# A change to a kernel

A Trainium2 kernel in raw Bass for eight cores. Each change is traced through the code before it is run; then its result is given, and at the end why.

## The inputs

From the reference program:

~~~python
D_MODEL = 1024
BATCH = 4
SEQ = 8192
DEPTH = 1
MIX_WIDTH = D_MODEL
SSD_WIDTH = MIX_WIDTH // 2
SSD_HEAD_DIM = 64
SSD_HEADS = SSD_WIDTH // SSD_HEAD_DIM
SSD_GROUPS = 2
SSD_HEADS_PER_GROUP = SSD_HEADS // SSD_GROUPS
D_STATE = 128
CONV_K = 5
CHUNK = 128
ATTN_WIDTH = MIX_WIDTH - SSD_WIDTH
HEAD_DIM = 64
ATTN_HEADS = ATTN_WIDTH // HEAD_DIM
ATTN_KV_HEADS = 2
Q_PER_KV = ATTN_HEADS // ATTN_KV_HEADS
WINDOW = 128
BLOCK = 128
ROPE_DIMS = HEAD_DIM // 4
ROPE_THETA = 500000.0
D_FF = 2816
N_MOD = 9
EPS = 1e-6
DT_MIN = 0.001
DT_MAX = 0.1
A_MIN = 1.0
A_MAX = 16.0
CONV_DIM = SSD_WIDTH + 2 * SSD_GROUPS * D_STATE
N_DT = 2 * SSD_HEADS
KV_WIDTH = ATTN_KV_HEADS * HEAD_DIM
S_Z = SSD_WIDTH
S_XBC = S_Z + CONV_DIM
S_DT = S_XBC + N_DT
S_Q = S_DT + ATTN_WIDTH
S_K = S_Q + KV_WIDTH
IN_WIDTH = S_K + KV_WIDTH
def setup_inputs(seed: int = 0) -> dict:
    key = jax.random.key(seed)
    ks = jax.random.split(key, 24)
    f32 = jnp.float32
    L = DEPTH
    def nrm(k, shape, s):
        return jax.random.normal(k, shape, f32) * s
    x = nrm(ks[0], (BATCH, SEQ, D_MODEL), 1.0)
    c = nrm(ks[1], (BATCH, D_MODEL), 1.0)
    positions = jnp.tile(jnp.arange(SEQ, dtype=jnp.int32)[None, :], (BATCH, 1))
    w_ada = nrm(ks[2], (L, D_MODEL, N_MOD * D_MODEL), 0.5 * D_MODEL ** -0.5)
    b_ada = nrm(ks[3], (L, N_MOD * D_MODEL), 0.01)
    norm_ffn1 = 1.0 + nrm(ks[4], (L, D_MODEL), 0.01)
    ffn1_wg = nrm(ks[5], (L, D_MODEL, D_FF), D_MODEL ** -0.5)
    ffn1_wu = nrm(ks[6], (L, D_MODEL, D_FF), D_MODEL ** -0.5)
    ffn1_wd = nrm(ks[7], (L, D_FF, D_MODEL), D_FF ** -0.5)
    norm_mix = 1.0 + nrm(ks[8], (L, D_MODEL), 0.01)
    w_in = nrm(ks[9], (L, D_MODEL, IN_WIDTH), D_MODEL ** -0.5)
    conv_w = nrm(ks[10], (L, CONV_K, CONV_DIM), CONV_K ** -0.5)
    conv_b = nrm(ks[11], (L, CONV_DIM), 0.01)
    dt0 = jnp.exp(jax.random.uniform(ks[12], (L, 2, SSD_HEADS), f32, math.log(DT_MIN), math.log(DT_MAX)))
    dt_bias = dt0 + jnp.log(-jnp.expm1(-dt0))
    a_log = jnp.log(jax.random.uniform(ks[13], (L, 2, SSD_HEADS), f32, A_MIN, A_MAX))
    d_skip = 1.0 + nrm(ks[14], (L, SSD_HEADS), 0.01)
    ssd_norm_w = 1.0 + nrm(ks[15], (L, SSD_WIDTH), 0.01)
    q_norm_w = 1.0 + nrm(ks[16], (L, HEAD_DIM), 0.01)
    k_norm_w = 1.0 + nrm(ks[17], (L, HEAD_DIM), 0.01)
    sink_logit = nrm(ks[18], (L, ATTN_HEADS), 0.5)
    w_out = nrm(ks[19], (L, MIX_WIDTH, D_MODEL), MIX_WIDTH ** -0.5)
    norm_ffn2 = 1.0 + nrm(ks[20], (L, D_MODEL), 0.01)
    ffn2_wg = nrm(ks[21], (L, D_MODEL, D_FF), D_MODEL ** -0.5)
    ffn2_wu = nrm(ks[22], (L, D_MODEL, D_FF), D_MODEL ** -0.5)
    ffn2_wd = nrm(ks[23], (L, D_FF, D_MODEL), D_FF ** -0.5)
    return {"x": x, "c": c, "positions": positions, "w_ada": w_ada, "b_ada": b_ada,
            "norm_ffn1": norm_ffn1, "ffn1_wg": ffn1_wg, "ffn1_wu": ffn1_wu, "ffn1_wd": ffn1_wd,
            "norm_mix": norm_mix, "w_in": w_in, "conv_w": conv_w, "conv_b": conv_b,
            "dt_bias": dt_bias, "a_log": a_log, "d_skip": d_skip, "ssd_norm_w": ssd_norm_w,
            "q_norm_w": q_norm_w, "k_norm_w": k_norm_w, "sink_logit": sink_logit, "w_out": w_out,
            "norm_ffn2": norm_ffn2, "ffn2_wg": ffn2_wg, "ffn2_wu": ffn2_wu, "ffn2_wd": ffn2_wd}
~~~

## The kernel

This version passes the check below. Parts that the changes do not touch are left out, as marked.

~~~python
import math
import itertools
import numpy as np
from contextlib import ExitStack
import concourse.bass as bass
import concourse.mybir as mybir
from concourse.bass_utils import run_bass_kernel_spmd
F32 = mybir.dt.float32; BF16 = mybir.dt.bfloat16; I32 = mybir.dt.int32
AF = mybir.ActivationFunctionType; ALU = mybir.AluOpType; AX = mybir.AxisListType
D = 1024; KC = 8; FF = 2816; FC = 22; INW = 2320
EPS = 1e-6
NSMALL = 848
# ... lines 13 to 15 left out
    def __init__(self, sem, step, keys, earlier=None):
        self.sem = sem; self.step = step; self.earlier = earlier
        self.order = list(keys); self.n = 0
# ... lines 19 to 21 left out
    def at(self, key):
        return self.sem, self.value[key]
    def tick(self, key):
        assert self.order[self.n] == key, (self.order[self.n], key)
        assert self.earlier is None or self.earlier.n == len(self.earlier.order)
        self.n += 1
        return self.sem, self.step
# ... lines 29 to 31 left out
    def wait_ge(self, sem, v):
        if self.seen.get(sem.name, 0) < v:
            self.seen[sem.name] = v
            self.e.wait_ge(sem, v)
# ... lines 36 to 54 left out
def build(S, debug=False):
# ... lines 56 to 58 left out
    ext_in = lambda n, sh, dt=F32: nc.dram_tensor(n, sh, dt, kind="ExternalInput").ap()
    scr = lambda n, sh, dt: nc.dram_tensor(n, sh, dt, kind="Internal").ap()
    xT = ext_in("xT", [D, S]); small = ext_in("small", [128, NSMALL]); pos_in = ext_in("pos", [128, NCH], I32)
    w_ada = ext_in("w_ada", [D, 9 * D])
    wg_in = [ext_in("wg1", [D, FF]), ext_in("wg2", [D, FF])]
    wu_in = [ext_in("wu1", [D, FF]), ext_in("wu2", [D, FF])]
    wd_in = [ext_in("wd1", [FF, D]), ext_in("wd2", [FF, D])]
    w_in_d = ext_in("w_in", [D, INW]); w_out_d = ext_in("w_out", [D, D])
    outT = nc.dram_tensor("outT", [D, SH], F32, kind="ExternalOutput").ap()
    wgb = [scr(f"wgb{i}", [11, 128, KC * 256], BF16) for i in range(2)]
    wub = [scr(f"wub{i}", [11, 128, KC * 256], BF16) for i in range(2)]
    wdb = [scr(f"wdb{i}", [8, 128, FC * 128], BF16) for i in range(2)]
    winb = scr("winb", [8, 128, KC * 256], BF16); DGD = scr("DGD", [8, 128, 640], BF16)
# ... lines 72 to 77 left out
    wav = by_kc(w_ada); xTv = by_kc(xT); X1v = by_kc(X1); outv = by_kc(outT); winv = by_kc(w_in_d)
    svg = [w.rearrange("(kc p) (s f) -> s p kc f", p=128, f=256) for w in wg_in]
    svu = [w.rearrange("(kc p) (s f) -> s p kc f", p=128, f=256) for w in wu_in]
    svd = [w.rearrange("(fc p) (m c) -> m p fc c", p=128, c=128) for w in wd_in]
    order = list(range(NT3)) + [F0] + list(range(NT1 - 1, F0, -1))
# ... lines 83 to 89 left out
        T = order[i]
# ... lines 91 to 98 left out
    with es:
        C = lambda n, sh, dt=F32: sbuf(nc, es, n, sh, dt)
        sm = C("sm", [O_SNW])
        ones_bf = C("ones_bf", [128], BF16); ident = C("ident", [128], BF16)
        LEb = C("LEb", [128], BF16); GEb = C("GEb", [128], BF16); GTb = C("GTb", [128], BF16); LTb = C("LTb", [128], BF16)
        LEf = C("LEf", [128]); GEf = C("GEf", [128]); onesf = C("onesf", [128])
        NEGp = C("NEGp", [128], BF16); NEGn = C("NEGn", [128], BF16)
        cosT = C("cosT", [NH + 4, 8]); sinT = C("sinT", [NH + 4, 8])
# ... lines 107 to 128 stand in the diff
        dt0 = T("dt0", [4, 16]); dt1 = T("dt1", [4, 16]); dt2 = T("dt2", [4, 16]); dt3 = T("dt3", [4, 16]); cst = T("cst", [2, 64])
# ... lines 130 to 154 left out
        ps = [t[:, :] for t in pst]; psb = [t[:, :].bitcast(BF16) for t in pst]
        sem = lambda n: es.enter_context(nc.semaphore(n))
        def sig(name, keys, earlier=None):
            return Signal(earlier.sem if earlier else sem(name), 1, keys, earlier)
# ... lines 159 to 173 stand in the diff
        s_sqB = sig("sqB", [(i, k) for i in TI for k in range(2)]); s_ssB = sig("ssB", [(i, k) for i in TI for k in range(2)]); s_rsB = sig("rstdB", TI)
        norms = [("A", 0)] + [n for i in range(NT1 - 1) for n in ([("B", i - 1)] if i else []) + [("A", i + 1)]] + [("B", NT1 - 2), ("B", NT1 - 1)] + [("A", i) for i in range(NT1, NI)]
        scaled = [(k, i, kc) for k, i in norms for kc in range(8)]; nth = {k: n for n, k in enumerate(scaled)}
# ... lines 177 to 184 left out
        s_hist = sig("xpre_edge", range(-1, NT1))
# ... lines 186 to 209 left out
        def conv_range(i, cc):
            if i == NT1: return xe, 0, 0, 256
            if i == 0: return xpre, 0, 128, 384
# ... lines 213 to 218 stand in the diff
            e = q.e
            def bank(key):
                b = 5 + next(turn) % 3
                where[key] = b
                if b in freed: q.wait_ge(*freed[b])
                return b
            def norm_sum(sq, squared, summed, kind, i, k):
                q.wait_ge(*squared.at((i, k)))
                if k == 0 and 4 in freed: q.wait_ge(*freed[4])
                for j in range(4):
# ... lines 229 to 234 stand in the diff
                if is_far(i):
# ... lines 236 to 241 left out
                m.then_inc(*s_kv.tick((i, k))); freed[b] = s_kve.at((i, k))
            def xproj(i, cc):
# ... lines 244 to 247 left out
                m.then_inc(*s_xp.tick((i, cc))); freed[b] = s_xe.at((i, cc))
# ... lines 249 to 315 left out
            def pre(i):
                q_at = {17: 0, 21: 1, 25: 2, 29: 3}; z_at = {15: 0, 19: 1, 23: 2, 27: 3}
                for s in range(38):
                    if s == 0: norm_sum(sqB, s_sqB, s_ssB, "B", i, 1)
                    if s == 5:
                        kv(i, 0)
                        if not is_far(i): kv(i, 1)
                    if s == 6 and not is_far(i): kv(i, 2); kv(i, 3)
                    if 7 <= s < 7 + nblk(i): xproj(i, s - 7)
                    if 9 <= s < 9 + nblk(i): conv(i, s - 9)
                    if s == 11: dt_sums(i)
                    if s == 13 and not is_far(i): k_tr(i)
                    if is_own(i):
                        if s - 4 in q_at: q_tr(i, q_at[s - 4])
                        if s in z_at: zq(i, z_at[s], 4, s_z, s_sz)
                        if s in q_at: zq(i, q_at[s], 6, s_q, s_qe)
                    for n, (c, j) in enumerate(chunks(i)):
                        b = 18 + 5 * n
                        if s == b: transposes(i, c, j)
                        if c < NH:
                            if s == b: cb(i, c, j)
                            if s == b + 1: seg(c, 0); seg(c, 1)
                            if s == b + 3: y(c, j)
                            if s == b + 4: state(c, xwf, s_sf, "sf", s_hf.at(c))
                        if s == b + 4: state(c, xwb, s_sb, "sb", s_sbt.at(c) if c < NH + 3 else s_hbf.at(c))
                    yield
# ... lines 342 to 367 left out
            def y_tr(n):
# ... lines 369 to 371 left out
                m.then_inc(*s_yt3.tick(n)); freed[k] = s_ym.at(n)
            def out(i, m):
# ... lines 374 to 376 left out
                o.then_inc(*s_om.tick((i, m))); freed[k] = s_x2.at((i, m))
            def post(i):
                n0 = 3 + 4 * (i - NT1)
                for s in range(38):
                    for j in range(4):
# ... lines 382 to 384 left out
                            yb(n); score(n, 0)
# ... lines 386 to 404 stand in the diff
                    for _ in itertools.chain(pre(LASTF), end(), post(NT1)): pass
                side = pre(i - 1) if 0 < i < NT1 else post(i + 1) if NT1 <= i < NI - 1 else iter(())
                q.wait_ge(*s_un.at(("A", i, 7)))
                for s in range(11):
# ... lines 409 to 432 stand in the diff
                        o.then_inc(*s_d.tick((i, m, k)))
                        if k == 0 and i + 1 < NT1 and m in (1, 3): norm_sum(sqA, s_sqA, s_ssA, "A", i + 1, m // 2)
                        if k == 0 and i < NT1 and m == 6: norm_sum(sqB, s_sqB, s_ssB, "B", i, 0)
                        next(side, None)
        def act_program(q):
            e = q.e
            e_free = []
            def square(i, k, sq, xs_, signal):
                e.activation(out=sq, in_=xa[i % 2][:, 4 * k:4 * k + 4, :], func=AF.Square).then_inc(*signal.tick((i, k)))
# ... lines 442 to 445 left out
            def root(kind, i, summed, signal):
# ... lines 447 to 449 left out
                e.activation(out=rstd, in_=ps[4][:, 0:512], func=AF.Ln, scale=1.0 / D, bias=epsv).then_inc(*q.own()); q.sync()
# ... lines 451 to 490 left out
            def taps(w):
                e.dma_start(out=DG[w % 2], in_=DGD[cq[w][1]].rearrange("p (k n) -> p k n", n=128)).then_inc(*s_dg[w % 2].tick(cq[w]))
            def slab(w):
                i, k = WR[w]
                s = {0: 2, 1: 3, 2: 4, 3: 5, 4: 0, 5: 1, 6: 6, 7: 7}[k]
                e.dma_start(out=wr[w % 2], in_=winb[s].rearrange("p (kc n) -> p kc n", n=256)).then_inc(*s_wr[w % 2].tick(WR[w]))
# ... lines 497 to 537 left out
            def pre(i):
# ... lines 539 to 584 left out
            def ymT_out(i, n):
# ... lines 586 to 588 left out
                e.activation(out=ymT[:, :, cols], in_=psb[where["ytr", n]][:, 0:1024].rearrange("p (a b) -> p a b", b=128), func=AF.Copy).then_inc(*s_ym.tick(n))
            def post(i):
                n0 = 3 + 4 * (i - NT1)
                for s in range(38):
                    for j in range(4):
                        n = n0 + j
                        if s == 6 * j:
                            if j > 0: ymT_out(i, n - 1)
# ... lines 597 to 633 stand in the diff
                        if m == 0: q.wait_ge(*s_xl[(i + 1) % 2].at((i + 1, 3)))
# ... lines 635 to 642 left out
        def dve_program(q):
            e = q.e
            def step(i):
                i.then_inc(*q.own()); q.sync()
            def scale(kind, i, which, u, kcs):
                for kc in kcs:
                    n = nth[kind, i, kc]
                    q.wait_ge(*s_nt.at((kind, i, kc)))
                    e.tensor_scalar(out=u[:, kc, :], in0=nt[n % 2], scalar1=Am[:, which * 8 + kc:which * 8 + kc + 1], scalar2=Bm(which, kc), op0=ALU.mult, op1=ALU.add).then_inc(*s_un.tick((kind, i, kc)))
# ... lines 652 to 745 left out
            def pre(i):
                q_at = {17: 0, 21: 1, 25: 2, 29: 3}; z_at = {15: 0, 19: 1, 23: 2, 27: 3}
                for s in range(38):
                    if 2 <= s < 6:
                        if s == 2 and i > 0: q.wait_ge(*(s_q.at((i - 1, 3)) if is_own(i - 1) else s_xp.at((i - 1, nblk(i - 1) - 1))))
                        scale("B", i, 1, u2, (2 * s - 4, 2 * s - 3))
                    if s == 6: dt_neg(i)
                    if s == 8: dt_sum(i)
                    if not is_far(i):
                        if s == 9: q.wait_ge(*s_kve.at((i, 3))); rms(kf, kss, s_kvr, i)
                        if s == 11: k_rope(i)
                    if 9 <= s < 9 + nblk(i): gate_conv(i, s - 9)
                    if s == 12: w_diff(i)
                    if s == 13: tables(i)
                    if is_own(i):
                        if s in z_at: z_gate(i, z_at[s])
                        if s - 1 in q_at: k = q_at[s - 1]; q.wait_ge(*s_qe.at((i, k))); rms(qf, qss, s_qv, (i, k))
                        if s - 2 in q_at: q_rope(i, q_at[s - 2])
                    for n, (c, j) in enumerate(chunks(i)):
                        b = 18 + 5 * n
                        if c < NH:
                            if s == b: cb_mask(c)
                            if s == b + 1: decay(c, 0)
                            if s == b + 2: decay(c, 1)
                            if s == b + 3: y_sum(c)
                            if s == b + 4: hf_next(c)
                        elif c > NH + 2 and s == b + 4: hb_next(c)
                    yield
# ... lines 774 to 796 left out
            def resid(i, m):
                q.wait_ge(*s_xl[i % 2].at((i, 3))); q.wait_ge(*s_om.at((i, m)))
                e.scalar_tensor_tensor(out=xa[i % 2][:, m, :], in0=ps[where["om", i, m]][:, 0:512], scalar=Gm[:, 8 + m:9 + m], in1=xa[i % 2][:, m, :], op0=ALU.mult, op1=ALU.add).then_inc(*s_x2.tick((i, m)))
            def post(i):
                n0 = 3 + 4 * (i - NT1)
                for s in range(38):
                    for j in range(4):
                        n = n0 + j
                        if s == 6 * j + 1: y_add(n)
# ... lines 806 to 814 stand in the diff
                step(e.tensor_scalar(out=mf, in0=dif, scalar1=0.0, scalar2=None, op0=op)); step(e.tensor_copy(out=mb, in_=mf))
# ... lines 816 to 822 left out
            for j, (dst, shift) in enumerate(((kf1, 0.0), (kf2, math.pi / 2))):
# ... lines 824 to 827 left out
                e.tensor_scalar(out=dst, in0=dst, scalar1=3.1415925, scalar2=-3.1415925, op0=ALU.min, op1=ALU.max).then_inc(*s_kfr.tick(j))
# ... lines 829 to 835 left out
            e.tensor_copy(out=cvsb, in_=cvs).then_inc(*s_cvsb.tick(0))
# ... lines 837 to 839 left out
            step(e.tensor_scalar(out=dsk2, in0=sm[:, O_DSK:O_DSK + 8], scalar1=0.5, scalar2=None, op0=ALU.mult))
            step(e.tensor_scalar(out=cb2, in0=sm[:, O_CB:O_CB + 8], scalar1=0.5, scalar2=None, op0=ALU.mult))
# ... lines 842 to 859 stand in the diff
                    for _ in pre(LASTF): pass
                    for _ in end(): pass
# ... lines 862 to 880 stand in the diff
            def step(i):
                i.then_inc(*q.own()); q.sync()
            def by_rstd(kind, i, r, kcs):
                q.wait_ge(*(s_rsA if kind == "A" else s_rsB).at(i))
                for kc in kcs:
                    n = nth[kind, i, kc]
                    if n > 1: q.wait_ge(*s_un.at(scaled[n - 2]))
                    e.tensor_tensor(out=nt[n % 2], in0=xa[i % 2][:, kc, :], in1=r, op=ALU.mult).then_inc(*s_nt.tick((kind, i, kc)))
            def edge(i):
                q.wait_ge(*s_cv.at((i, nblk(i) - 1)))
                if i < NT3:
                    e.tensor_copy(out=xpre[:, :, 0:130], in_=xpre[:, :, 512:642]).then_inc(*s_hist.tick(i))
                elif i == NT3:
# ... lines 894 to 896 left out
                    e.memset(xpre[:, :, 512:514], 0.0).then_inc(*s_hist.tick(i))
# ... lines 898 to 925 left out
            def pre(i):
                q_at = {17: 0, 21: 1, 25: 2, 29: 3}
                for s in range(38):
                    if 2 <= s < 6: by_rstd("B", i, rstd, (2 * s - 4, 2 * s - 3))
                    if not is_far(i):
                        if s == 10: head_rstd(kss, s_kvr, i, s_kr)
                        if s == 14: eb_table(i)
                    if s == 9 + nblk(i): edge(i)
                    if is_own(i) and s - 1 in q_at: head_rstd(qss, s_qv, (i, q_at[s - 1]), s_qr)
                    for n, (c, j) in enumerate(chunks(i)):
                        b = 18 + 5 * n
                        if s == b - 1 and c < NH: q.wait_ge(*s_tab.at(i)); decay_in(c)
                        if s == b + 1: q.wait_ge(*s_tab.at(i)); weighted(c)
                    yield
# ... lines 940 to 945 left out
            def carry(n):
# ... lines 947 to 951 left out
                e.tensor_tensor(out=hb, in0=hb2, in1=sbl[p], op=ALU.add).then_inc(*s_hb.tick(n)); q.wait_ge(*s_hb.at(n))
            def y_rstd(n):
# ... lines 954 to 956 left out
                e.tensor_tensor(out=gss[:, 1:2], in0=gss[:, 1:2], in1=nhalf, op=ALU.pow).then_inc(*s_gr.tick(n)); q.wait_ge(*s_gr.at(n))
            def post(i):
                n0 = 3 + 4 * (i - NT1)
                for s in range(38):
                    for j in range(4):
# ... lines 962 to 965 left out
# ... lines 966 to 991 stand in the diff
# ... lines 992 to 994 left out
# ... lines 995 to 1002 stand in the diff
                        elif k is not None: cast_down(1, k - 11)
# ... lines 1004 to 1008 left out
        def sp_program(q):
# ... lines 1010 to 1014 left out
            def load_x(i, k):
                src = xTv if i < NT1 else X1v
                if i >= NT1: o = order.index(tile_of[i]); q.wait_ge(*s_xo[o % 2].at((o, 3)))
                e.dma_start(out=xa[i % 2][:, part(k), :], in_=src[:, part(k), tokens(i)]).then_inc(*s_xl[i % 2].tick((i, k)))
            def store_x(i, k):
# ... lines 1020 to 1025 stand in the diff
                for s in range(38):
                    if not is_far(i):
                        if s == 7:
                            q.wait_ge(*s_kve.at((i, 3)))
                            n = 4 if is_own(i) else 1
                            e.dma_start(out=VES[c0 + 1:c0 + 1 + n].rearrange("c p n -> p c n"), in_=vx[:, 0:n, :]).then_inc(*s_veo.tick(i))
# ... lines 1032 to 1069 left out
            def post(i):
# ... lines 1071 to 1086 stand in the diff
                    q.wait_ge(*s_hbf.at(NH + 3)); q.wait_ge(*s_hfb.at(NH - 1)); q.wait_ge(*s_veo.at(NT3)); q.wait_ge(*s_kto.at(NT3)); q.wait_ge(*s_ebo.at(NT3))
# ... lines 1088 to 1102 stand in the diff
                        if is_own(i - 1) or i > NT1: q.wait_ge(*s_xo[(i - 1) % 2].at((i - 1, 3)))
                        load_x(i + 1, s - 5)
                    next(beside, None); next(beside, None)
                for m in range(8):
# ... lines 1107 to 1113 stand in the diff
            for p in range(2): q.wait_ge(*s_xo[p].at(s_xo[p].order[-1]))
# ... lines 1115 to 1195 left out
~~~

## The check

Each version is built for the chip and then run in the instruction-level simulator with its race detector on. The run must end, and the outputs must be finite and agree with the reference within bounds. A version can fail by a data race, a semaphore race, a deadlock, NaN or inf, wrong values, a read of memory that it has not written, or a refusal by the build. The simulator fills memory that was never written with NaN and refuses most reads of bytes that still belong to an earlier tile.

## Change 1, to the kernel above

~~~diff
--- before.py
+++ after.py
@@ -107,22 +107,23 @@
         a_neg = C("a_neg", [16]); esink = C("esink", [8]); qw8 = C("qw8", [64]); dsk2 = C("dsk2", [8]); cb2 = C("cb2", [8])
         MKF = C("MKF", [128]); MKB = C("MKB", [128])
         hb = C("hb", [512]); hbb = C("hbb", [512], BF16)
-        modv = C("modv", [72]); Am = C("Am", [24]); Gm = C("Gm", [24]); nhalf = C("nhalf", [1]); epsv = C("epsv", [1])
+        modv = C("modv", [72]); Am = C("Am", [24]); Gm = C("Gm", [24]); nhalf = C("nhalf", [1]); cvsb = C("cvsb", [8], BF16); epsv = C("epsv", [1]); mark = C("mark", [1])
         Bm = lambda i, kc: modv[:, (3 * i) * 8 + kc:(3 * i) * 8 + kc + 1]
+        xa = [C(f"xa{i}", [KC, 512]) for i in range(2)]
+        sqA = C("sqA", [4, 512], BF16); sqB = C("sqB", [4, 512], BF16); u1 = C("u1", [KC, 512], BF16); h1 = C("h1", [FC, 512], BF16)
+        rstd = C("rstd", [512]); th = [C(f"th{i}", [512]) for i in range(2)]; nt = [C(f"nt{i}", [512]) for i in range(2)]
+        wg = [C(f"wgs{i}", [KC, 256], BF16) for i in range(2)]; wu = [C(f"wus{i}", [KC, 256], BF16) for i in range(2)]
+        wd = [C(f"wds{i}", [11, 128], BF16) for i in range(3)]
         e0 = ExitStack(); T = lambda n, sh, dt=F32: sbuf(nc, e0, n, sh, dt)
         dif = T("dif", [128]); GTf = T("GTf", [128]); LTf = T("LTf", [128]); identf = T("identf", [128])
         posi = T("posi", [NCH], I32); posf = T("posf", [NCH]); invf = T("invf", [8])
         ang = T("ang", [NH + 4, 8]); kf1 = T("kf1", [NH + 4, 8]); kf2 = T("kf2", [NH + 4, 8]); ki = T("ki", [NH + 4, 8], I32)
-        cvs = T("cvs", [8]); cvsb = T("cvsb", [8], BF16); DGs = T("DGs", [8, 5, 128], BF16); zt = T("zt", [256], BF16)
-        wab = [T(f"wab{i}", [KC, 1024]) for i in range(2)]; wbb = [T(f"wbb{i}", [KC, 1024], BF16) for i in range(2)]
+        cvs = T("cvs", [8]); DGs = T("DGs", [8, 5, 128], BF16); zt = T("zt", [256], BF16)
+        wab = [T(f"wab{i}", [KC, 256]) for i in range(3)]; wbb = [T(f"wbb{i}", [KC, 256], BF16) for i in range(2)]
+        w32 = [T(f"w32_{i}", [2048]) for i in range(4)]
         e0.close()
-        xa = [C(f"xa{i}", [KC, 512]) for i in range(2)]
-        sqA = C("sqA", [4, 512], BF16); u1 = C("u1", [KC, 512], BF16); h1 = C("h1", [FC, 512], BF16)
-        rstd = C("rstd", [512]); th = [C(f"th{i}", [512]) for i in range(2)]; nt = [C(f"nt{i}", [512]) for i in range(2)]
-        wg = [C(f"wgs{i}", [KC, 256], BF16) for i in range(2)]; wu = [C(f"wus{i}", [KC, 256], BF16) for i in range(2)]
-        wd = [C(f"wds{i}", [11, 128], BF16) for i in range(3)]
         e1 = ExitStack(); T = lambda n, sh, dt=F32: sbuf(nc, e1, n, sh, dt)
-        sqB = T("sqB", [4, 512], BF16); u2 = T("u2", [KC, 512], BF16)
+        u2 = T("u2", [KC, 512], BF16)
         wkv = T("wkv", [KC, 272], BF16); wr = [T(f"wr{i}", [KC, 256], BF16) for i in range(2)]; DG = [T(f"DG{i}", [5, 128], BF16) for i in range(2)]
         xpre = T("xpre", [8, 642], BF16); xe = T("xe", [6, 260], BF16); xc = T("xc", [8, 512], BF16)
         ct = T("ct", [512]); cv = T("cv", [512])
@@ -159,15 +160,17 @@
         dsig = lambda n, keys: Signal(sem(n), 16, keys)
         s_sm = dsig("sm_in", [0]); s_pos = dsig("pos_in", [0]); s_iota = sig("iota", [0]); s_kfr = sig("angle", [0, 1]); s_tab0 = sig("sincos", [0, 1])
         s_exps = sig("exps", [0, 1, 2]); s_cvsb = sig("cvsb", [0]); s_dgs = sig("taps", [0]); s_dgo = dsig("taps_out", [0]); s_zpo = dsig("zero_out", [0, 1])
-        s_wab = [dsig(f"wab_in{i}", range(i, 9, 2)) for i in range(2)]
-        s_wcd = sig("wada_cast_dve", range(9)); s_wca = sig("wada_cast_act", range(9)); s_mod = sig("mod_mm", range(9)); s_pre = sig("prepared", [0])
-        s_cg = dsig("gate_cast", range(22)); s_cu = dsig("up_cast", range(22)); s_cd = dsig("down_cast", range(16)); s_cw = dsig("win_cast", range(8)); s_wkv = dsig("kv_weights", [0])
+        s_wab = [dsig(f"wab_in{p}", range(p, 20, 3)) for p in range(3)]; s_wal = [dsig(f"wab_late{p}", range(20 + p, 36, 2)) for p in range(2)]
+        s_wcd = sig("wada_cast_dve", range(0, 36, 2)); s_wca = sig("wada_cast_act", range(1, 36, 2)); s_mod = sig("mod_mm", range(36)); s_mv = sig("mod_vec", range(4)); s_pre = sig("prepared", [0])
+        s_w32 = [dsig(f"w32_in{p}", range(p, 38, 4)) for p in range(4)]; s_32g = sig("gate_cast32", range(11)); s_32u = sig("up_cast32", range(11)); s_32d = sig("down_cast32", range(16))
+        s_guo = [dsig(f"gate_up_out{p}", [(s, k) for s in range(p, 11, 2) for k in range(2)]) for p in range(2)]; s_sd = [dsig(f"down_out{p}", range(p, 16, 3)) for p in range(3)]
+        s_cg = dsig("gate_cast", range(11, 22)); s_cu = dsig("up_cast", range(11, 22)); s_cd = dsig("down_cast", range(8, 16)); s_cw = dsig("win_cast", range(8)); s_wkv = dsig("kv_weights", [0])
         IT = range(NI)
         up = [(i, f) for i in IT for f in range(FC)]
         s_xl = [dsig(f"x_in{p}", [(i, k) for i in range(p, NI, 2) for k in range(4)]) for p in range(2)]
         s_xo = [dsig(f"x_out{p}", [(i, k) for i in range(p, NI, 2) if is_own(i) or i >= NT1 for k in range(4)]) for p in range(2)]
-        s_wg = [dsig(f"wg_in{p}", range(p, NI * 11, 2)) for p in range(2)]; s_wu = [dsig(f"wu_in{p}", range(p, NI * 11, 2)) for p in range(2)]
-        s_wd = [dsig(f"wd_in{p}", range(p, NI * 16, 3)) for p in range(3)]
+        s_wg = [dsig(f"wg_in{p}", range(11 + (p + 1) % 2, NI * 11, 2)) for p in range(2)]; s_wu = [dsig(f"wu_in{p}", range(11 + (p + 1) % 2, NI * 11, 2)) for p in range(2)]
+        s_wd = [dsig(f"wd_in{p}", [w for w in range(16, NI * 16) if w % 3 == p]) for p in range(3)]
         s_g = sig("gate_mm", up); s_u = sig("up_mm", up); s_th = sig("tanh", up); s_sg = sig("silu", up); s_h = sig("hidden", up)
         s_d = sig("down_mm", [(i, m, k) for i in IT for m in range(8) for k in range(2)]); s_x = sig("x_new", [(i, m) for i in IT for m in range(8)])
         s_sqA = sig("sqA", [(i, k) for i in IT for k in range(2)]); s_ssA = sig("ssA", [(i, k) for i in IT for k in range(2)]); s_rsA = sig("rstdA", IT)
@@ -213,6 +216,14 @@
             if is_own(i): return xpre, 0, 0, 512
             if i == NT3: return xpre, 0, 0, 512 if cc < 6 else 128
             return xpre, 126, 0, 384 if order[i] == NT1 - 1 else 512
+        h32 = h1.rearrange("p f n -> p (f n)").bitcast(F32)
+        def ada(k):
+            if k < 20: return wab[k % 3], wbb[k % 2]
+            o = (k % 2) * 2048
+            by = lambda a: a[:, o:o + 2048].rearrange("p (kc n) -> p kc n", n=256)
+            return by(h32), by(u1.rearrange("p kc n -> p (kc n)"))
+        ada_bank = lambda k: 7 if k < 8 else 6 if k < 12 else 5 if k < 20 else 0
+        ada_ready = lambda k: (s_wab[k % 3] if k < 20 else s_wal[k % 2]).at(k)
         q_cols = lambda ap: ap.rearrange("p (c h d) -> p c h d", h=4, d=64)
         half_of = lambda i: slice(4 * (order[i] % 2), 4 * (order[i] % 2) + 4)
         def pe_program(q):
@@ -229,6 +240,13 @@
                     m = e.matmul(ps[4][:, 0:512], ones_bf, sq[:, j, :], start=k == 0 and j == 0, stop=k == 1 and j == 3)
                 m.then_inc(*summed.tick((i, k)))
                 freed[4] = (s_rsA if kind == "A" else s_rsB).at(i)
+            def modulate(k):
+                w = ada(k)[1]; b = ada_bank(k)
+                q.wait_ge(*(s_wca if k % 2 else s_wcd).at(k))
+                for j in range(2):
+                    for kc in range(KC):
+                        m = e.matmul(ps[b][:, 2 * k + j:2 * k + j + 1], w[:, kc, j * 128:(j + 1) * 128], cvsb[:, kc:kc + 1], start=kc == 0, stop=kc == KC - 1)
+                m.then_inc(*s_mod.tick(k))
             def kv(i, k):
                 q.wait_ge(*s_wkv.at(0)); q.wait_ge(*s_un.at(("B", i, 7)))
                 b = bank(("kv", i, k))
@@ -386,19 +404,15 @@
                         if s == 6 * j + 1: score(n, 1)
                         if s == 6 * j + 2: score(n, 2)
                         if s == 6 * j + 4: pv(n, 0); pv(n, 1)
+                    if i == NT1 and 2 <= s < 18: modulate(18 + s)
                     if s == 25: y_tr(n0 + 3)
                     if 26 <= s < 30: out(i, 2 * s - 52); out(i, 2 * s - 51)
                     if s == 30: norm_sum(sqA, s_sqA, s_ssA, "A", i, 0)
                     if s == 32: norm_sum(sqA, s_sqA, s_ssA, "A", i, 1)
                     yield
+            freed[5] = s_mv.at(2); freed[6] = s_mv.at(1); freed[7] = s_mv.at(0)
             q.wait_ge(*s_cvsb.at(0))
-            for blk in range(9):
-                q.wait_ge(*s_wcd.at(blk)); q.wait_ge(*s_wca.at(blk))
-                for j in range(8):
-                    for kc in range(KC):
-                        m = e.matmul(ps[0][:, blk * 8 + j:blk * 8 + j + 1], wbb[blk % 2][:, kc, j * 128:(j + 1) * 128], cvsb[:, kc:kc + 1], start=kc == 0, stop=kc == KC - 1)
-                m.then_inc(*s_mod.tick(blk))
-            q.wait_ge(*s_pre.at(0))
+            for k in range(8): modulate(k)
             norm_sum(sqA, s_sqA, s_ssA, "A", 0, 0); norm_sum(sqA, s_sqA, s_ssA, "A", 0, 1)
             for i in IT:
                 if i == NT1:
@@ -409,24 +423,29 @@
                     w = i * 11 + s
                     for j in range(2):
                         f = 2 * s + j; k = i * FC + f; b = (f % 2) * 2
-                        q.wait_ge(*s_wg[w % 2].at(w))
+                        if i > 0: q.wait_ge(*s_wg[w % 2].at(w))
+                        else: q.wait_ge(*s_32g.at(s))
+                        if i == NT1 and f == 0: q.wait_ge(*s_mv.at(3))
                         if f > 1: q.wait_ge(*s_h.at((i, f - 2)))
                         elif i > 0: q.wait_ge(*s_x.at((i - 1, 4 + b)))
                         for kc in range(KC):
                             m = e.matmul(ps[b][:, 0:512], wg[w % 2][:, kc, j * 128:(j + 1) * 128], u1[:, kc, :], start=kc == 0, stop=kc == KC - 1)
                         m.then_inc(*s_g.tick((i, f)))
-                        q.wait_ge(*s_wu[w % 2].at(w))
+                        if i > 0: q.wait_ge(*s_wu[w % 2].at(w))
+                        else: q.wait_ge(*s_32u.at(s))
                         if f < 2 and i > 0: q.wait_ge(*s_x.at((i - 1, 5 + b)))
                         for kc in range(KC):
                             m = e.matmul(ps[b + 1][:, 0:512], wu[w % 2][:, kc, j * 128:(j + 1) * 128], u1[:, kc, :], start=kc == 0, stop=kc == KC - 1)
                         m.then_inc(*s_u.tick((i, f)))
+                        if i == 0 and 3 <= f < 15: modulate(5 + f)
                         next(side, None)
                 for m in range(8):
                     if m < 4: q.wait_ge(*s_h.at((i, 20 + m // 2)))
                     else: q.wait_ge(*s_x.at((i, m - 4)))
                     for k in range(2):
                         w = (i * 8 + m) * 2 + k
-                        q.wait_ge(*s_wd[w % 3].at(w))
+                        if i > 0: q.wait_ge(*s_wd[w % 3].at(w))
+                        else: q.wait_ge(*s_32d.at(w))
                         if m == 0 and k == 1: q.wait_ge(*s_h.at((i, 21)))
                         for f in range(11):
                             o = e.matmul(ps[m % 4][:, 0:512], wd[w % 3][:, f, :], h1[:, 11 * k + f, :], start=k + f == 0, stop=k == 1 and f == 10)
@@ -597,37 +616,48 @@
                             prob(n, 0)
                         if s == 6 * j + 1: prob(n, 1); hb_copy(n)
                         if s == 6 * j + 2: prob(n, 2); y_square(n)
+                    if i == NT1 and 1 <= s < 17 and s % 2 == 0: ada_cast(19 + s)
                     if s == 25: ymT_out(i, n0 + 3)
                     if s == 28: q.wait_ge(*s_x2.at((i, 3))); squareA(i, 0)
                     if s == 30: q.wait_ge(*s_x2.at((i, 7))); squareA(i, 1)
                     if s == 32: root("A", i, s_ssA, s_rsA)
                     yield
+            def ada_cast(k):
+                src, dst = ada(k)
+                q.wait_ge(*ada_ready(k))
+                if k % 20 > 1: q.wait_ge(*s_mod.at(k - 2))
+                e.activation(out=dst, in_=src, func=AF.Copy).then_inc(*s_wca.tick(k))
+            def cast32(s):
+                q.wait_ge(*s_w32[2 * s % 4].at(2 * s))
+                if s > 1: q.wait_ge(*s_u.at((0, 2 * s - 3))); q.wait_ge(*s_guo[s % 2].at((s - 2, 1)))
+                e.activation(out=wg[s % 2], in_=w32[2 * s % 4].rearrange("p (kc n) -> p kc n", n=256), func=AF.Copy).then_inc(*s_32g.tick(s))
             q.wait_ge(*s_kfr.at(0)); e.activation(out=sinT, in_=kf1, func=AF.Sin).then_inc(*s_tab0.tick(0))
             q.wait_ge(*s_kfr.at(1)); e.activation(out=cosT, in_=kf2, func=AF.Sin).then_inc(*s_tab0.tick(1))
             q.wait_ge(*s_sm.at(0))
             e.activation(out=cvs, in_=sm[:, O_C:O_C + 8], func=AF.Silu).then_inc(*s_exps.tick(0))
             e.activation(out=a_neg, in_=sm[:, O_ALOG:O_ALOG + 16], func=AF.Exp).then_inc(*s_exps.tick(1))
             e.activation(out=esink, in_=sm[:, O_SINK:O_SINK + 8], func=AF.Exp).then_inc(*s_exps.tick(2))
-            for blk in range(9):
-                q.wait_ge(*s_wab[blk % 2].at(blk))
-                if blk > 1: q.wait_ge(*s_mod.at(blk - 2))
-                e.activation(out=wbb[blk % 2][:, 4:8, :], in_=wab[blk % 2][:, 4:8, :], func=AF.Copy).then_inc(*s_wca.tick(blk))
+            for k in range(1, 8, 2): ada_cast(k)
             q.wait_ge(*s_pre.at(0))
+            cast32(0)
             q.wait_ge(*s_xl[0].at((0, 3))); squareA(0, 0); squareA(0, 1); root("A", 0, s_ssA, s_rsA)
-            q.wait_ge(*s_cw.at(7)); q.wait_ge(*s_dgo.at(0))
-            slab(0); slab(1); taps(0); taps(1)
             for i in IT:
                 if i == NT1:
                     for _ in pre(LASTF): pass
                     for _ in end(): pass
                     hb_copy(2)
                     for _ in post(NT1): pass
+                if i == 1:
+                    q.wait_ge(*s_32d.at(15)); q.wait_ge(*s_32u.at(10)); q.wait_ge(*s_cw.at(7)); q.wait_ge(*s_dgo.at(0))
+                    slab(0); slab(1); taps(0); taps(1)
                 side = pre(i - 1) if 0 < i < NT1 else post(i + 1) if NT1 <= i < NI - 1 else iter(())
                 for f in range(FC):
                     q.wait_ge(*s_g.at((i, f)))
                     n = i * FC + f
                     if n > 1: q.wait_ge(*s_h.at(up[n - 2]))
                     e.activation(out=th[f % 2], in_=ps[(f % 2) * 2][:, 0:512], func=AF.Tanh, scale=0.5).then_inc(*s_th.tick((i, f)))
+                    if i == 0 and f % 2 == 0 and f < 20: cast32(f // 2 + 1)
+                    if i == 0 and 2 <= f < 14 and f % 2: ada_cast(6 + f)
                     next(side, None)
                 for m in range(8):
                     if i + 1 < NT1 and m in (0, 2):
@@ -806,9 +836,30 @@
                         if s == 6 * j + 4: y_norm(n)
                         if s == 6 * j + 4: attn(n, 0)
                         if s == 6 * j + 5: attn(n, 1)
+                    if i == NT1 and 1 <= s < 17 and s % 2: ada_cast(19 + s)
+                    if i == NT1 and s == 19: mod_vec(3, 5, 9)
                     if 26 <= s < 30: resid(i, 2 * s - 52); resid(i, 2 * s - 51)
+                    if s == 33 and i == NT1: q.wait_ge(*s_mod.at(35))
                     if 33 <= s < 37: scale("A", i, 2, u1, (2 * s - 66, 2 * s - 65))
                     yield
+            def ada_cast(k):
+                src, dst = ada(k)
+                q.wait_ge(*ada_ready(k))
+                if k % 20 > 1: q.wait_ge(*s_mod.at(k - 2))
+                e.tensor_copy(out=dst, in_=src).then_inc(*s_wcd.tick(k))
+            def mod_vec(n, b0, b1):
+                r = slice(8 * b0, 8 * b1)
+                q.wait_ge(*s_mod.at(4 * b1 - 1))
+                step(e.tensor_tensor(out=modv[:, r], in0=ps[ada_bank(4 * b0)][:, r], in1=sm[:, O_BADA + 8 * b0:O_BADA + 8 * b1], op=ALU.add))
+                for blk in range(b0, b1):
+                    i = blk // 3; v = modv[:, 8 * blk:8 * blk + 8]
+                    if blk % 3 == 1: step(e.scalar_tensor_tensor(out=Am[:, i * 8:(i + 1) * 8], in0=v, scalar=1.0, in1=sm[:, O_GAIN + i * 8:O_GAIN + (i + 1) * 8], op0=ALU.add, op1=ALU.mult))
+                    if blk % 3 == 2: step(e.tensor_scalar(out=Gm[:, i * 8:(i + 1) * 8], in0=v, scalar1=1.0, scalar2=1.0 if i == 1 else 0.25, op0=ALU.add, op1=ALU.mult))
+                e.memset(mark, 0.0).then_inc(*s_mv.tick(n)); q.wait_ge(*s_mv.at(n))
+            def cast32(w):
+                q.wait_ge(*s_w32[(22 + w) % 4].at(22 + w))
+                if w > 2: q.wait_ge(*s_d.at((0, (w - 3) // 2, (w - 3) % 2))); q.wait_ge(*s_sd[w % 3].at(w - 3))
+                e.tensor_copy(out=wd[w % 3], in_=w32[(22 + w) % 4][:, 0:1408].rearrange("p (f c) -> p f c", c=128)).then_inc(*s_32d.tick(w))
             q.wait_ge(*s_iota.at(0))
             step(e.memset(onesf, 1.0)); step(e.tensor_copy(out=ones_bf, in_=onesf)); step(e.memset(nhalf, -0.5)); step(e.memset(epsv, EPS)); step(e.memset(zt, 0.0))
             for mf, mb, op in ((LEf, LEb, ALU.is_ge), (GEf, GEb, ALU.is_le), (GTf, GTb, ALU.is_lt), (LTf, LTb, ALU.is_gt)):
@@ -842,18 +893,9 @@
             for mk, tri, k in ((MKF, LTf, 0), (MKB, GTf, 1)):
                 step(e.scalar_tensor_tensor(out=mk, in0=identf, scalar=sm[:, O_FLAG + k:O_FLAG + k + 1], in1=tri, op0=ALU.mult, op1=ALU.add))
                 step(e.tensor_scalar(out=mk, in0=mk, scalar1=0.25, scalar2=None, op0=ALU.mult))
-            for blk in range(9):
-                q.wait_ge(*s_wab[blk % 2].at(blk))
-                if blk > 1: q.wait_ge(*s_mod.at(blk - 2))
-                e.tensor_copy(out=wbb[blk % 2][:, 0:4, :], in_=wab[blk % 2][:, 0:4, :]).then_inc(*s_wcd.tick(blk))
-            q.wait_ge(*s_mod.at(8)); q.wait_ge(*s_tab0.at(1)); q.wait_ge(*s_dgo.at(0)); q.wait_ge(*s_zpo.at(1))
-            step(e.tensor_tensor(out=modv, in0=ps[0][:, 0:72], in1=sm[:, O_BADA:O_BADA + 72], op=ALU.add))
-            for i in range(3):
-                step(e.scalar_tensor_tensor(out=Am[:, i * 8:(i + 1) * 8], in0=modv[:, (3 * i + 1) * 8:(3 * i + 2) * 8], scalar=1.0, in1=sm[:, O_GAIN + i * 8:O_GAIN + (i + 1) * 8], op0=ALU.add, op1=ALU.mult))
-                step(e.tensor_scalar(out=Gm[:, i * 8:(i + 1) * 8], in0=modv[:, (3 * i + 2) * 8:(3 * i + 3) * 8], scalar1=1.0, scalar2=1.0 if i == 1 else 0.25, op0=ALU.add, op1=ALU.mult))
+            for k in range(0, 8, 2): ada_cast(k)
+            mod_vec(0, 0, 2)
             e.memset(hb, 0.0).then_inc(*s_pre.tick(0))
-            q.wait_ge(*s_pre.at(0))
-            step(e.memset(hf, 0.0)); step(e.memset(hfb, 0.0))
             scale("A", 0, 0, u1, range(8))
             for i in IT:
                 if i == NT1:
@@ -862,19 +904,27 @@
                     for _ in post(NT1): pass
                 side = pre(i - 1) if 0 < i < NT1 else post(i + 1) if NT1 <= i < NI - 1 else iter(())
                 which = 0 if i < NT1 else 2
+                if i == 1: q.wait_ge(*s_32g.at(10)); q.wait_ge(*s_32u.at(10)); q.wait_ge(*s_dgo.at(0)); q.wait_ge(*s_zpo.at(1)); step(e.memset(hf, 0.0)); step(e.memset(hfb, 0.0))
                 for f in range(FC):
                     b = (f % 2) * 2
                     q.wait_ge(*s_th.at((i, f)))
                     e.scalar_tensor_tensor(out=th[f % 2], in0=th[f % 2], scalar=1.0, in1=ps[b][:, 0:512], op0=ALU.add, op1=ALU.mult).then_inc(*s_sg.tick((i, f)))
                     q.wait_ge(*s_sg.at((i, f))); q.wait_ge(*s_u.at((i, f)))
                     e.tensor_tensor(out=h1[:, f, :], in0=ps[b + 1][:, 0:512], in1=th[f % 2], op=ALU.mult).then_inc(*s_h.tick((i, f)))
+                    if i == 0:
+                        if 2 <= f < 14 and f % 2 == 0: ada_cast(6 + f)
+                        if f == 7: mod_vec(1, 2, 3)
+                        if f == 16: mod_vec(2, 3, 5)
+                        if f >= 20: cast32(f - 20)
                     next(side, None)
                 for m in range(8):
                     if i + 1 < NT1:
                         if m >= 4: scale("A", i + 1, 0, u1, (2 * m - 8, 2 * m - 7))
+                    if i == 0 and m > 0: cast32(2 * m + 1)
                     next(side, None)
                     q.wait_ge(*s_d.at((i, m, 1)))
                     e.scalar_tensor_tensor(out=xa[i % 2][:, m, :], in0=ps[m % 4][:, 0:512], scalar=Gm[:, which * 8 + m:which * 8 + m + 1], in1=xa[i % 2][:, m, :], op0=ALU.mult, op1=ALU.add).then_inc(*s_x.tick((i, m)))
+                    if i == 0 and m < 7: cast32(2 * m + 2)
                     next(side, None)
         def pool_program(q):
             e = q.e
@@ -966,26 +1016,25 @@
                         if s == 6 * j + 3: y_rstd(n)
                     if 33 <= s < 37: by_rstd("A", i, rstd, (2 * s - 66, 2 * s - 65))
                     yield
+            def cast32(s):
+                L = 2 * s + 1
+                q.wait_ge(*s_w32[L % 4].at(L))
+                if s > 1: q.wait_ge(*s_u.at((0, 2 * s - 3))); q.wait_ge(*s_guo[s % 2].at((s - 2, 1)))
+                e.tensor_copy(out=wu[s % 2], in_=w32[L % 4].rearrange("p (kc n) -> p kc n", n=256)).then_inc(*s_32u.tick(s))
             e.iota(dif, pattern=[[1, 128]], base=0, channel_multiplier=-1, allow_small_or_imprecise_dtypes=True).then_inc(*s_iota.tick(0))
             def cast_up(l, s):
                 e.dma_start(out=wgb[l][s].rearrange("p (kc f) -> p kc f", f=256), in_=svg[l][s]).then_inc(*s_cg.tick(l * 11 + s))
                 e.dma_start(out=wub[l][s].rearrange("p (kc f) -> p kc f", f=256), in_=svu[l][s]).then_inc(*s_cu.tick(l * 11 + s))
             def cast_down(l, m):
                 e.dma_start(out=wdb[l][m].rearrange("p (fc c) -> p fc c", c=128), in_=svd[l][m]).then_inc(*s_cd.tick(l * 8 + m))
-            for s in range(11): cast_up(0, s)
-            for m in range(8): cast_down(0, m)
             q.wait_ge(*s_dgs.at(0))
             e.dma_start(out=DGD.rearrange("c p n -> p c n"), in_=DGs.rearrange("p c k n -> p c (k n)")).then_inc(*s_dgo.tick(0))
             e.dma_start(out=KTS[0], in_=zt[:, 0:128]).then_inc(*s_zpo.tick(0))
             e.dma_start(out=VES[0], in_=zt[:, 0:130]).then_inc(*s_zpo.tick(1))
-            for s in range(8):
-                e.dma_start(out=winb[s].rearrange("p (kc n) -> p kc n", n=256), in_=winv[:, :, s * 256:(s + 1) * 256]).then_inc(*s_cw.tick(s))
             q.wait_ge(*s_pre.at(0))
-            e.dma_start(out=wkv, in_=winv[:, :, 2048:2320]).then_inc(*s_wkv.tick(0))
-            step(e.memset(vx, 1.0))
-            e.memset(xpre[:, :, 128:130], 0.0).then_inc(*s_hist.tick(-1))
+            cast32(0)
             by_rstd("A", 0, rstd, range(8))
-            second = iter(range(19)); per = -(-19 // NT1)
+            second = iter(range(19)); per = -(-19 // (NT1 - 1))
             for i in IT:
                 if i == NT1:
                     for _ in pre(LASTF): pass
@@ -995,8 +1044,16 @@
                     for n in range(3): carry(n)
                     for _ in post(NT1): pass
                 side = pre(i - 1) if 0 < i < NT1 else post(i + 1) if NT1 <= i < NI - 1 else iter(())
-                for f in range(FC): next(side, None)
-                if i < NT1:
+                if i == 1:
+                    q.wait_ge(*s_32d.at(15)); q.wait_ge(*s_32g.at(10)); q.wait_ge(*s_zpo.at(1))
+                    e.dma_start(out=wkv, in_=winv[:, :, 2048:2320]).then_inc(*s_wkv.tick(0))
+                    step(e.memset(vx, 1.0))
+                    e.memset(xpre[:, :, 128:130], 0.0).then_inc(*s_hist.tick(-1))
+                for f in range(FC):
+                    if i == 0 and f % 2 == 0 and f < 20: cast32(f // 2 + 1)
+                    if i == 0 and 8 <= f < 16: e.dma_start(out=winb[f - 8].rearrange("p (kc n) -> p kc n", n=256), in_=winv[:, :, (f - 8) * 256:(f - 7) * 256]).then_inc(*s_cw.tick(f - 8))
+                    next(side, None)
+                if 0 < i < NT1:
                     for _ in range(per):
                         k = next(second, None)
                         if k is not None and k < 11: cast_up(1, k)
@@ -1020,6 +1077,27 @@
                 q.wait_ge(*s_x.at((i, 7)))
                 dst = X1v if i < NT1 else outv
                 e.dma_start(out=dst[:, part(k), tokens(i)], in_=xa[i % 2][:, part(k), :]).then_inc(*s_xo[i % 2].tick((i, k)))
+            def ada_load(k):
+                if k < 20: ring, p = s_wab[k % 3], k - 3
+                else: ring, p = s_wal[k % 2], k - 2
+                if p >= (0 if k < 20 else 20): q.wait_ge(*(s_wca if p % 2 else s_wcd).at(p))
+                e.dma_start(out=ada(k)[0], in_=wav[:, :, k * 256:(k + 1) * 256]).then_inc(*ring.tick(k))
+            def load32(L):
+                if L > 3:
+                    v = L - 4
+                    q.wait_ge(*(s_32d.at(v - 22) if v > 21 else s_32u.at(v // 2) if v % 2 else s_32g.at(v // 2)))
+                if L < 22:
+                    src = (svu if L % 2 else svg)[0][L // 2]
+                    e.dma_start(out=w32[L % 4].rearrange("p (kc n) -> p kc n", n=256), in_=src).then_inc(*s_w32[L % 4].tick(L))
+                else:
+                    w = L - 22
+                    e.dma_start(out=w32[L % 4][:, 0:1408].rearrange("p (f c) -> p f c", c=128), in_=svd[0][w // 2][:, 11 * (w % 2):11 * (w % 2) + 11, :]).then_inc(*s_w32[L % 4].tick(L))
+            def store_up(s):
+                q.wait_ge(*s_32g.at(s)); e.dma_start(out=wgb[0][s].rearrange("p (kc f) -> p kc f", f=256), in_=wg[s % 2]).then_inc(*s_guo[s % 2].tick((s, 0)))
+                q.wait_ge(*s_32u.at(s)); e.dma_start(out=wub[0][s].rearrange("p (kc f) -> p kc f", f=256), in_=wu[s % 2]).then_inc(*s_guo[s % 2].tick((s, 1)))
+            def store_down(w):
+                q.wait_ge(*s_32d.at(w))
+                e.dma_start(out=wdb[0][w // 2].rearrange("p (fc c) -> p fc c", c=128)[:, 11 * (w % 2):11 * (w % 2) + 11, :], in_=wd[w % 3]).then_inc(*s_sd[w % 3].tick(w))
             def pre(i):
                 q_at = {17: 0, 21: 1, 25: 2, 29: 3}; z_at = {15: 0, 19: 1, 23: 2, 27: 3}
                 c0 = 4 * order[i]
@@ -1071,16 +1149,28 @@
                 n0 = 3 + 4 * (i - NT1)
                 for s in range(38):
                     if s % 6 == 0 and s < 24 and n0 + s // 6 + 1 < NH + 3: chunk(n0 + s // 6 + 1)
+                    if i == NT1 and 2 <= s < 16: ada_load(20 + s)
                     yield
             e.dma_start(out=sm, in_=small[:, 0:O_SNW]).then_inc(*s_sm.tick(0))
             e.dma_start(out=posi, in_=pos_in).then_inc(*s_pos.tick(0))
-            for blk in range(9):
-                if blk > 1: q.wait_ge(*s_wcd.at(blk - 2)); q.wait_ge(*s_wca.at(blk - 2))
-                e.dma_start(out=wab[blk % 2], in_=wav[:, :, blk * 1024:(blk + 1) * 1024]).then_inc(*s_wab[blk % 2].tick(blk))
-            q.wait_ge(*s_pre.at(0))
-            for k in range(4): load_x(0, k)
-            beside = itertools.chain(range(38 + 6), *[pre(i) for i in range(NT1)])
-            for i in IT:
+            for k in range(8):
+                ada_load(k)
+                if k == 2:
+                    for j in range(4): load_x(0, j)
+            for s in range(11):
+                load32(2 * s); load32(2 * s + 1)
+                if s < 6: ada_load(8 + 2 * s); ada_load(9 + 2 * s)
+                if s > 1: store_up(s - 2)
+                if 6 <= s < 10: load_x(1, s - 6)
+            for w in range(16):
+                load32(22 + w)
+                if w < 2: store_up(9 + w)
+                if w > 3: store_down(w - 4)
+            for w in range(12, 16): store_down(w)
+            beside = itertools.chain(range(6), *[pre(i) for i in range(NT1)])
+            for p in range(2): q.wait_ge(*s_guo[p].at(s_guo[p].order[-1]))
+            for p in range(3): q.wait_ge(*s_sd[p].at(s_sd[p].order[-1]))
+            for i in range(1, NI):
                 l = 0 if i < NT1 else 1
                 if i == NT1:
                     for _ in beside: pass
@@ -1088,15 +1178,16 @@
                     q.wait_ge(*s_qto.at(OQ[-1])); q.wait_ge(*s_szo.at(OQ[-1])); q.wait_ge(*s_ypo.at(NH - 1)); q.wait_ge(*s_sbo.at(NH + 2)); q.wait_ge(*s_cto.at(NH - 1))
                     e.dma_start(out=snw, in_=small[:, O_SNW:O_SNW + 512]).then_inc(*s_snw.tick(0))
                     for n in range(4): chunk(n)
+                    q.wait_ge(*s_d.at((NT1 - 1, 7, 1)))
+                    ada_load(20); ada_load(21)
                     for _ in post(NT1): pass
                     beside = itertools.chain(*[post(k) for k in range(NT1 + 1, NI)])
                 for s in range(11):
                     w = i * 11 + s
                     if w > 1: v = w - 2; q.wait_ge(*s_u.at((v // 11, (v % 11) * 2 + 1)))
-                    q.wait_ge(*s_cg.at(l * 11 + s)); q.wait_ge(*s_cu.at(l * 11 + s))
+                    if l: q.wait_ge(*s_cg.at(l * 11 + s)); q.wait_ge(*s_cu.at(l * 11 + s))
                     e.dma_start(out=wg[w % 2], in_=wgb[l][s].rearrange("p (kc f) -> p kc f", f=256)).then_inc(*s_wg[w % 2].tick(w))
                     e.dma_start(out=wu[w % 2], in_=wub[l][s].rearrange("p (kc f) -> p kc f", f=256)).then_inc(*s_wu[w % 2].tick(w))
-                    if i == 0 and s < 4: load_x(1, s)
                     if i > 0 and (is_own(i - 1) or i > NT1) and s in (2, 3): store_x(i - 1, 2 * s - 4); store_x(i - 1, 2 * s - 3)
                     if 0 < i < NI - 1 and 5 <= s < 9:
                         if i <= NT1: q.wait_ge(*s_nt.at(("B", i - 1, 7)))
@@ -1107,7 +1198,7 @@
                     for k in range(2):
                         w = (i * 8 + m) * 2 + k
                         if w > 2: v = w - 3; q.wait_ge(*s_d.at((v // 16, v % 16 // 2, v % 2)))
-                        if k == 0: q.wait_ge(*s_cd.at(l * 8 + m))
+                        if k == 0 and l: q.wait_ge(*s_cd.at(l * 8 + m))
                         e.dma_start(out=wd[w % 3], in_=wdb[l][m].rearrange("p (fc c) -> p fc c", c=128)[:, 11 * k:11 * k + 11, :]).then_inc(*s_wd[w % 3].tick(w))
                         next(beside, None)
             for k in range(4): store_x(NI - 1, k)
~~~

### Trace

1. The diff, hunk by hunk.
 - Allocation: `cvsb` and `mark` become permanent; `xa`, `sqA`, `sqB`, `u1`, `h1`, `rstd`, `th`, `nt`, `wg`, `wu`, `wd` move ahead of the temporary region `e0`; `wab` becomes three 8 KiB slots, `wbb` two 4 KiB slots, `w32` four 8 KiB slots.
 - Signals: `s_wab` (3 rings), `s_wal`, per-block `s_wcd`/`s_wca`/`s_mod` over 36 blocks, `s_mv`, `s_w32`, `s_32g/u/d`, `s_guo`, `s_sd`.
 - Helpers: `h32`, `ada`, `ada_bank` (PSUM banks 7, 6, 5, 0), `ada_ready`.
 - PE: `modulate(k)` in the preamble (k 0 to 7), in tile 0 (8 to 19) and in `post(NT1)` (20 to 35); tile 0 takes weights from `s_32g/u/d`.
 - ACT: `ada_cast` for odd k, `cast32` into `wg`.
 - DVE: `ada_cast` for even k, `mod_vec`, `cast32` into `wd`.
 - Pool: `cast32` into `wu`; weight casts of layer 0 removed; `wkv`, `vx`, `xpre` setup moved to tile 1.
 - SP: `ada_load`, `load32`, `store_up`, `store_down`; tile 0 leaves the main loop.

2. Space. The `xa`..`wd` group plus `sqB` is 32+4+4+8+22+2+4+4+8+8+8.25 = 104.25 KiB. It was already permanent before, except the 4 KiB of `sqB`, which only moves out of `e1`. The permanent-plus-`e1` total therefore grows by tens of bytes. The temporary buffers now lie where `e1` later lies. No obvious overflow; the full total cannot be formed from the printed lines.

3. Modulation columns. `modulate(k)` writes columns 2k and 2k+1.
 - `mod_vec(0, 0, 2)` reads columns 0:16 of bank 7 (k 0 to 7).
 - `mod_vec(1, 2, 3)` reads 16:24 of bank 6 (k 8 to 11).
 - `mod_vec(2, 3, 5)` reads 24:40 of bank 5 (k 12 to 19).
 - `mod_vec(3, 5, 9)` reads 40:72 of bank 0 (k 20 to 35).
 Each waits `s_mod.at(4 * b1 - 1)`: 7, 11, 19, 35. Banks match. While DVE reads a bank, the next modulate targets another one, and the gate matmul at `i == NT1 and f == 0` waits `s_mv.at(3)` before retaking bank 0. Banks 5 to 7 pass on through `freed[5] = s_mv.at(2)` and its siblings.

4. Late blocks. `ada(k)` for k ≥ 20 uses 4096 of the 5632 fp32 words of `h32` and all 4096 elements of `u1`. Could they overwrite live data of tile NT1-1? `q.wait_ge(*s_d.at((NT1 - 1, 7, 1)))` precedes `ada_load(20)`, so gate, up and down matmuls have finished with `u1` and `h1`. At the other end, `scale("A", i, 2, u1, ...)` follows `q.wait_ge(*s_mod.at(35))`. Both ends hold.

5. Preamble progress. SP issues `ada_load(0..7)`; k=3 waits cast 0, k=7 waits cast 4. Cast 4 on DVE waits `s_mod.at(2)`, and PE reaches `modulate(2)` after DVE cast 2. ACT casts 1, 3, 5, 7. PE finishes `modulate(7)`, DVE runs `mod_vec(0)` and ticks `s_pre`, and ACT and Pool reach `cast32(0)`. SP has moved on to `load32(0)` and `load32(1)`. All start.

6. SP's next loop, run by hand.
 - s=0: `load32(0)`, `load32(1)`, then `ada_load(8)` (p=5, ACT preamble) and `ada_load(9)` (p=6, DVE preamble).
 - s=1: `load32(2)`, `load32(3)` with no wait, `ada_load(10)` (p=7), `ada_load(11)` (p=8, waits `s_wcd.at(8)`). Cast 8 is DVE at f=2. It needs g and u of f=2, so slab 1 of `wg` and `wu`, cast at f=0 from L=2 and L=3, already issued. It also needs `ada_load(8)`, issued, and `s_mod.at(6)`. So cast 8 happens and SP passes.
 - s=2: `load32(4)` waits `s_32g.at(0)`, `load32(5)` waits `s_32u.at(0)`; both done. Next `ada_load(12)`: p=9, odd, so SP waits `s_wca.at(9)`. Only after `ada_load(13)` does `if s > 1: store_up(s - 2)` give `store_up(0)`.

7. Is cast 9 reachable without `store_up(0)`? ACT's tile 0 body is `if i == 0 and f % 2 == 0 and f < 20: cast32(f // 2 + 1)` followed by `if i == 0 and 2 <= f < 14 and f % 2: ada_cast(6 + f)`.
 - f=0: `cast32(1)`; s > 1 is false, so it runs.
 - f=1: no cast.
 - f=2: `cast32(2)`. It waits `s_w32[0]` for L=4 (issued), then `s_u.at((0, 1))` (PE does that), then `s_guo[0].at((0, 1))`.
 - f=3: `ada_cast(9)`, the first tick that satisfies `s_wca.at(9)`.
 `s_guo[0]`'s keys begin (0,0), (0,1), each worth 16, so the wait is for 32. The only lines that tick it are the two DMAs in `store_up(0)`.

8. The cycle follows. ACT at f=2 waits for `store_up(0)`. SP has `store_up(0)` behind `ada_load(12)`, which waits for ACT's `ada_cast(9)` at f=3, behind ACT's wait at f=2. Could a wait be elided by `seen`? SP's highest earlier `s_wca` waits are p=1, 3, 5, 7, value 4; key 9 has value 5, so the wait is emitted. ACT has not waited on `s_guo[0]` before, so its wait is emitted too. Could another queue supply either increment? `s_wca` ticks only in ACT's `ada_cast`, and `s_guo` only in SP's `store_up`. The waits are separate instructions in each program's own stream, and the Trainium skill states that each engine has its own instruction stream and synchronizes only through semaphores.

9. Other engines cannot break it. Pool's `cast32(2)` at f=2 also waits `s_guo[0].at((0, 1))`. PE runs f=3 with slab 1, then `modulate(8)`; it may compute the gate of f=4 only after `s_32g.at(2)`, which ACT never ticks. DVE goes on to wait for f=4's tanh. All stop.

10. Remaining places, briefly. `store_up(9)` and `store_up(10)` occur at w=0 and 1 of the down loop. The reload of `wg`/`wu` for tile 1 waits the last `s_guo` and `s_sd` values. Pool defers `wkv`, `vx` and `xpre` until `s_32d.at(15)` and `s_32g.at(10)`, so the staging slots are free. None of this is reached.

11. Weighing. No certain refusal or earlier memory fault appears in the printed lines, and the cyclic wait between SP's `ada_load(12)` and ACT's `cast32(2)` is present on every schedule, early in tile 0. The forecast is a deadlock.

Verdict before the run: it deadlocks (chance of passing: 4 in 100).

### Result

The version deadlocked.

~~~text
DeadlockException: Deadlock detected!
simulate(): machine quiescent with 5 timeline(s) still parked — deadlock:
  Core 0: SP waits for ACT, ACT waits for SP.
  Core 0: SP is stuck at I-38024 (EventSemaphore, just before kernel.py:1084): wada_cast_act (Sem116) is 4 and must be >= 5. ACT I-23695 (Activation, kernel.py:629) would add 1, but comes 7 instructions after I-23688, where ACT is stuck; 13 more instructions would add to it.
  Core 0: ACT is stuck at I-23688 (EventSemaphore, just before kernel.py:633): gate_up_out0 (Sem127) is 0 and must be >= 32. SP I-38028 (DMACopy, kernel.py:1096) would add 16, but comes 4 instructions after I-38024, where SP is stuck; 11 more instructions would add to it.
  Core 0: PL is stuck at I-36110 (EventSemaphore, just before kernel.py:1023): gate_up_out0 (Sem127) is 0 and must be >= 32. SP I-38028 (DMACopy, kernel.py:1096) would add 16, but comes 4 instructions after I-38024, where SP is stuck; 11 more instructions would add to it.
  Core 0: DVE is stuck at I-28820 (EventSemaphore, just before kernel.py:911): tanh (Sem150) is 3 and must be >= 4. ACT I-23692 (Activation, kernel.py:658) would add 1, but comes 4 instructions after I-23688, where ACT is stuck; 524 more instructions would add to it.
  Core 0: PE is stuck at I-281 (EventSemaphore, just before kernel.py:432): gate_cast32 (Sem124) is 2 and must be >= 3. ACT I-23689 (Activation, kernel.py:633) would add 1, but comes 1 instruction after I-23688, where ACT is stuck; 8 more instructions would add to it.
~~~

## Trying a fix

Steps 6 to 8 found this fault: SP stuck with wada_cast_act at 4 of 5, ACT and Pool with gate_up_out0 at 0 of 32. The repair is to issue `store_up(s - 2)` before that turn's `ada_load` pair; its own casts are already awaited by `load32`.

~~~diff
--- before.py
+++ after.py
@@ -1160,6 +1160,6 @@
             for s in range(11):
                 load32(2 * s); load32(2 * s + 1)
+                if s > 1: store_up(s - 2)
                 if s < 6: ada_load(8 + 2 * s); ada_load(9 + 2 * s)
-                if s > 1: store_up(s - 2)
                 if 6 <= s < 10: load_x(1, s - 6)
             for w in range(16):
~~~

`load32(2 * s)` and `load32(2 * s + 1)` already wait for both casts of slab s-2, so the moved stores add no new dependency. Casts 9 to 16, followed through s=2 to s=5, then find their slabs and blocks issued. Counts and space stay unchanged. The hidden risk is reuse of the temporary region in tile 1, where Pool writes `wkv` after waiting for `s_zpo` but not `s_dgo`, and left-out waits in `post(NT1)`. A pass is more likely than not. Chance of passing: 74 in 100.

The patched version passed the check.

The pass confirms that the swap of two printed lines is enough, and it bears out the forecast's walk through s=2 to s=5. It cures the fault: every load, cast and store of the change remains, and only the issue order on SP changes. The race that the forecast feared over `s_dgo`, and the left-out waits in `post(NT1)`, brought no failure in the simulator; the patched version was not run on a chip.

## Why change 1 failed

Two in-order instruction streams, each waiting for an increment behind the other's wait, can never proceed. Before the change, SP's preamble issued only loads, and layer 0's casts were Pool DMAs, so no cast on ACT waited for a store from SP. The Trainium skill's page on hangs names an unsatisfiable set of semaphore waits as a kernel hang, so a chip would hang too (not run).

The trace in hindsight. The forecast was right. Step 8 decided it, on the waits found in steps 6 and 7. Step 9's account of Pool and PE also matches the message. Step 9 is off by one on DVE: it says that DVE waits for f=4's tanh, but the message has "tanh (Sem150) is 3 and must be >= 4", and the fourth tick of `s_th` is the one for f=3, since ACT stops after the tanh of f=2. The forecast does not rest on this. The result settles that SP gets past `ada_load(11)` and `load32(5)`, and that neither wait of the cycle was elided. Step 2 left the space total open; the version built and ran. Steps 3, 4 and 10 concern code that the failing run did not reach in full. The patched version ran through it and passed, so no second fault showed.

To carry over. When one DMA-issuing queue interleaves several staged streams, list for each wait on it which engine's tick frees it, and check that this engine does not first need, directly or through another engine, a transfer issued later on the same queue; run the first trips where slots are reused.
